# A change to a kernel

A Trainium2 kernel in raw Bass. Each change is traced through the code before it is run; then its result is given, and at the end why.

## The inputs

From the reference program:

~~~python
D_MODEL = 2048
BATCH = 1
SEQ = 512
DEPTH = 1
GRID_W = 64
CTX_LEN = 256
EPS = 1e-6
A_HEADS = 8
A_DK = 128
A_DV = 128
A_W = A_HEADS * A_DV
A_CONV = 5
A_CHUNK = 64
B_HEADS = 8
B_KV = 2
B_HD = 128
B_W = B_HEADS * B_HD
Q_BLOCK = 128
ROPE_THETA = 10000.0
CONV_CH = 2 * A_HEADS * A_DK + A_W
IN_COLS = 2 * A_HEADS * A_DK + 2 * A_W + 4 * A_HEADS + 2 * B_W + 2 * B_KV * B_HD + 2 * D_MODEL
kernel_name = 'hybrid_gdn_gqa_dit_block'
_drawn_inputs = setup_inputs
def setup_inputs(seed: int = 0) -> dict:
    key = jax.random.key(seed)
    ks = jax.random.split(key, 18)
    f32 = jnp.float32
    nrm = lambda k, shape, s: jax.random.normal(k, shape, f32) * s
    dt = jnp.exp(jax.random.uniform(ks[9], (DEPTH, 2, A_HEADS), f32,
                                    minval=float(np.log(1e-3)), maxval=float(np.log(1e-1))))
    return {
        'x': nrm(ks[0], (BATCH, SEQ, D_MODEL), 1.0),
        'c': nrm(ks[1], (BATCH, D_MODEL), 1.0),
        'ctx': nrm(ks[2], (BATCH, CTX_LEN, D_MODEL), 1.0),
        'c_ctx': nrm(ks[3], (D_MODEL,), 1.0),
        'w_mod': nrm(ks[4], (DEPTH, D_MODEL, 3 * D_MODEL), 0.5 * D_MODEL ** -0.5),
        'b_mod': nrm(ks[5], (DEPTH, 3 * D_MODEL), 0.01),
        'norm_w': 1.0 + nrm(ks[6], (DEPTH, D_MODEL), 0.02),
        'w_in': nrm(ks[7], (DEPTH, D_MODEL, IN_COLS), D_MODEL ** -0.5),
        'conv_w': nrm(ks[8], (DEPTH, A_CONV, CONV_CH), A_CONV ** -0.5),
        'a_log': jnp.log(jax.random.uniform(ks[10], (DEPTH, 2, A_HEADS), f32, minval=1.0, maxval=16.0)),
        'dt_bias': dt + jnp.log(-jnp.expm1(-dt)),
        'a_norm_w': 1.0 + nrm(ks[11], (DEPTH, A_DV), 0.02),
        'q_norm_w': 1.0 + nrm(ks[12], (DEPTH, B_HD), 0.02),
        'k_norm_w': 1.0 + nrm(ks[13], (DEPTH, B_HD), 0.02),
        'w_proj_a': nrm(ks[14], (DEPTH, A_W, D_MODEL), A_W ** -0.5),
        'w_proj_b': nrm(ks[15], (DEPTH, B_W, D_MODEL), B_W ** -0.5),
        'w_out': nrm(ks[16], (DEPTH, D_MODEL, D_MODEL), D_MODEL ** -0.5),
    }
def setup_inputs(seed=0):
    import zlib
    import numpy as np
    out = dict(_drawn_inputs(seed))
    spreads = {}
    factors = {'ctx': 5.595,
     'c_ctx': 4.62,
     'b_mod': 8.0,
     'norm_w': 8.0,
     'a_log': 2.847,
     'a_norm_w': 8.0,
     'q_norm_w': 8.0,
     'k_norm_w': 8.0}
    for name, (base, spread) in spreads.items():
        noise = np.random.default_rng([zlib.crc32(name.encode()), seed]).standard_normal(out[name].shape)
        drawn = base * np.exp(spread * noise) if base else spread * noise
        out[name] = __import__('jax').numpy.asarray(drawn.astype(out[name].dtype))
    for name, factor in factors.items():
        out[name] = (out[name] * factor).astype(out[name].dtype)
    return out
~~~

## The kernel

This version passes the check below. Parts that the changes do not touch are left out, as marked.

~~~python
from contextlib import ExitStack
import numpy as np
import concourse.bass as bass
from concourse import mybir
P = 128
DM = 2048
SEQ = 512
CTX = 256
TOK = SEQ + CTX
HEADS = 8
CONV = 5
KV = 2
HD = 128
KT = DM // P
LT = SEQ // P
CT = CTX // P
# ... lines 17 to 22 stand in the diff
COL_BQ, COL_BKV, COL_BZ, COL_BR = 4128, 5152, 5664, 6688
IDENT, LE, GE, GT, LT_, ONES, EYE32, NEG32 = 0, 128, 256, 384, 512, 640, 768, 800
SEL = NEG32 + 64
NCONST = SEL + 8
QUARTERS = 1.5 * 2 ** 21
def shape_constants():
    a = np.arange(P)
    t, i = a[:, None], a[None, :]
    parts = [t == i, t <= i, t >= i, t > i, t < i, np.ones((P, P), bool)]
    r, j = (a % 32)[:, None], np.arange(32)[None, :]
    parts.append(r == j)
    parts.append(-1.0 * (r > j))
    parts.append(-1.0 * (r < j))
    parts.append(t % 32 == np.arange(8)[None, :])
    consts = np.concatenate(parts, axis=1).astype(np.float32)
    assert consts.shape == (P, NCONST)
# ... lines 39 to 81 left out
        at = [n for n, p in enumerate(pieces) if p["g"] == gi]
# ... lines 83 to 87 left out
    at, end = {}, 0
# ... lines 89 to 126 left out
def build(nc, x, c, ctx, c_ctx, w_mod, b_mod, norm_w, w_in, conv_w, a_log, dt_bias, a_norm_w, q_norm_w,
# ... lines 128 to 130 left out
    GROUPS, PIECES = projection_plan()
    UNITS, PAIRS, AT_KK, KK_END, N_SLOTS = scan_plan()
    N_UNITS, N_LAT = len(UNITS), sum(u["lat"] for u in UNITS)
    NP = len(PIECES)
# ... lines 135 to 139 left out
    PAS = [gi for gi, g in enumerate(GROUPS) if g["kind"] == "pa"]
    G_BKV = G_AB + 1
    GATES = [gi for gi, g in enumerate(GROUPS) if g["kind"] == "gate"]
    BQS = [gi for gi, g in enumerate(GROUPS) if g["kind"] == "bq"]
    OUTS = [gi for gi, g in enumerate(GROUPS) if g["kind"] == "out"]
    N_GATE0 = GROUPS[GATES[0]]["first"]
    N_BQ0 = GROUPS[BQS[0]]["first"]
    N_PA0 = GROUPS[PAS[0]]["first"]
    N_MERGE0 = GROUPS[PAS[-1]]["last"] + 1
    N_OUT0 = GROUPS[OUTS[0]]["first"]
    N_FIN = N_GATE0 + 1 + -(-KK_END // 4)
    assert N_FIN + 15 <= N_BQ0, N_FIN - N_BQ0
    whole = [p["kind"] in ("mod", "ab") for p in PIECES]
    parts_made = np.cumsum([not w for w in whole]).tolist()
    SPLIT = [n for n in range(NP) if not whole[n]]
    mods_made = np.cumsum([p["kind"] == "mod" for p in PIECES]).tolist()
    MOD_AT = [n for n in range(NP) if PIECES[n]["kind"] == "mod"]
# ... lines 157 to 163 stand in the diff
    LOADS = []
    for n in range(NP):
        if n not in EARLY_AT and n != BRIDGE:
            LOADS.append(n)
        LOADS += [MOD_AT[m] + 1 for m in EARLY if n == MOD_AT[m - 8]]
        LOADS += [BRIDGE] * (n == MOD_AT[58])
    assert sorted(LOADS) == list(range(NP))
    RING_AT = [n for n in range(NP) if PIECES[n]["kind"] != "mod"]
    MODG = [dict(k0=2 * (q // 4), nk=2, col=2 * DM + 512 * (q % 4), width=512, kind="mod") for q in range(32)]
    MODG_AT = [N_FIN + r for r in (1, 2, 3, 4, *range(7, 11), *(11 + 2 * (i // 3) + (i % 3 == 2) for i in range(24)))]
    assert MODG_AT[-1] < GROUPS[BQS[0]]["last"]
    X_AT = [1 + 2 * t for t in range(NT)]
    COLS_AT = [g["last"] + 2 for g in MODS[:-1]] + [MODS[-1]["last"]]
    MODV_AT = [n + 1 for n in COLS_AT]
    H_AT = [max(MODV_AT[gi], X_AT[-1] + 6) for gi, g in enumerate(MODS) if g["scale"]]
# ... lines 179 to 190 stand in the diff
    def at(name, shape, off, dt=f32):
        return nc.alloc_sbuf_tensor_at(name, shape, dt, offset=base + off)
    consts = at("consts", [P, NCONST], A_CONST)
    beyond = [at(f"beyond{d}", [P, P], A_MASKS + 512 * d) for d in (0, 1)]
    small_top = [A_SMALL]
    def small(name, shape):
        n = int(np.prod(shape[1:])) * 4
        n = (n + 31) // 32 * 32
        t = at(name, shape, small_top[0])
        small_top[0] += n
        assert small_top[0] <= A_RING, small_top[0] - A_RING
        return t
    cols = small("cols", [P, 97])
    convw = small("convw", [P, 120])
    stat = small("stat", [P, 16])
    beta = small("beta", [P, NT * 16])
    betar = beta
    off_wrow = small_top[0]
    gdec = small("gdec", [P, NT * 16])
    crow = small("crow", [P, NT * 16])
    ngr = small("ngr", [P, NT * 16])
    off_dec = small_top[0]
    DEC = small("decays", [P, NT * 2, 3, 8])
    rk = small("rk", [P, 48])
    rq = small("rq", [P, 32])
    alog = small("alog", [P, 16])
    dtb = small("dt_bias_rows", [P, 16])
    sc2 = small("silu_c", [P, KT, 2])
    wrow = at("w_rows", [P, 256], off_wrow)
    ssq_o = at("ssq_o", [P, 32], off_dec)
# ... lines 221 to 229 stand in the diff
    raw_mod = [at(f"w_raw_mod{i}", [P, 1024], a) for i, a in enumerate(A_MODS)]
    RING_MOD = len(raw_mod)
    hc_hi = at("hc_hi", [P, KT, CTX], A_C, f32r)
    hc_lo = at("hc_lo", [P, KT, CTX], A_C + 16384, f32r)
    xnT = at("xnT", [P, KT, TOK], A_G)
    A_X = [A_G + 49152, A_G + 57344, A_H + 8192, A_H + 16384, A_H + 40960, A_H + 49152]
    xt = [at(f"x_rows{t}", [P, DM], a) for t, a in enumerate(A_X)]
    junk = at("junk", [P, DM], A_T)
    rows = at("rows", [97, P], A_T + 8192)
    crows = at("conv_rows", [120, P], A_T + 8704)
    modv = at("mod_vec", [P, 2, KT, 2], A_T + 9216)
    mrow = at("mod_rows", [P, 512], A_T + 9728)
    G_Q, G_K, G_V, G_O = A_G, A_G + 16384, A_G + 32768, A_G + 49152
    qT = at("qT", [P, HEADS, SEQ], G_Q)
    kTl = at("kT_latent", [P, HEADS, SEQ], G_K)
    vl = at("v_latent", [P, LT, 1024], G_V)
# ... lines 246 to 280 left out
    gsum_all = at("gate_sums", [P, DM], A_H + 22528)
    pa_gate = [at(f"pa_gates{i}", [P, 512], A_H + 53248 + 2048 * i) for i in range(2)]
    pa_out = [at(f"pa_stage{i}", [P, 512], A_H + 57344 + 2048 * i) for i in range(2)]
    sqj = at("square_out", [P, P], A_T + 12288)
    q_hi = at("att_q_hi", [P, HEADS, SEQ], A_H, f32r)
    q_lo = at("att_q_lo", [P, HEADS, SEQ], G_V + 16384, f32r)
    k_hi = at("att_k_hi", [P, KV, TOK], A_H + 16384, f32r)
    k_lo = [at(f"att_k_lo{kv}", [P, TOK], (A_H + 30720, A_MASKS)[kv], f32r) for kv in range(KV)]
    v_hl = at("att_v", [P, NT, 512], A_C + 16384, f32r)
    pt_hi = at("probsT_hi", [P, NT, SEQ], A_H + 34816, f32r)
    pt_lo_a = at("probsT_lo_a", [P, 4, SEQ], A_T, f32r)
    pt_lo_b = at("probsT_lo_b", [P, 2, SEQ], G_V + 12288, f32r)
    pt_lo_c = at("probsT_lo_c", [P, NT, SEQ], A_H, f32r)
    atmp = [at(f"a_tmp{i}", [P, 512], A_C + 2048 * i) for i in range(2)]
    probs = [at(f"probs{i}", [P, TOK], A_H + 47104 + 3072 * i) for i in range(2)]
# ... lines 296 to 298 left out
    btmp = at("b_tmp", [P, 512], A_H + 63488)
# ... lines 300 to 305 left out
    m_hi = at("m_hi", [P, KT, SEQ], A_H, f32r)
    m_lo = at("m_lo", [P, KT, SEQ], A_H + 32768, f32r)
# ... lines 308 to 321 left out
    with ExitStack() as stack:
        PS = stack.enter_context(nc.psum_tensor("psum", [P, 8 * 512], f32))
        sems = {}
        def S(name):
            if name not in sems:
                sems[name] = stack.enter_context(nc.semaphore(name))
            return sems[name]
        def bank(b, n=512, off=0):
# ... lines 330 to 340 left out
        def v_of(head, tile):
            t = vl[:, tile] if tile < LT else vc[:, tile - LT]
            return t[:, head * P:(head + 1) * P]
        HALF_BLOCKS = [[(64 * b + 32 * d, 64 * b + 32 * (1 - d)) for b in (0, 1)] for d in (0, 1)]
        def unit_col(d, tile, head):
            return tile * 16 + d * 8 + head
        def src_of(p):
            w = {"pa": w_proj_a, "merge": w_proj_b, "out": w_out, "mod": w_mod}.get(p["kind"], w_in)
            return w[0, p["k0"] * P:(p["k0"] + p["nk"]) * P, p["col"]:p["col"] + p["width"]].rearrange(
                "(t p) n -> p t n", p=P)
        def part(t, p):
            return t[:, 0:p["nk"] * p["width"]]
        def part3(t, p):
            return part(t, p).rearrange("p (t n) -> p t n", n=p["width"])
        def raw_of(n):
            if PIECES[n]["kind"] == "mod":
# ... lines 357 to 363 stand in the diff
                eng.wait_ge(S("mod_evac"), gi - 1)
            if g["kind"] == "conv" and gi - G_CONV0 >= 2:
                eng.wait_ge(S("conv_raw"), 2 * (gi - G_CONV0 - 1))
            if g["kind"] == "ab":
                eng.wait_ge(S("v_evac"), 8)
            if g["kind"] == "bkv":
                eng.wait_ge(S("conv_raw"), 24)
            if g["kind"] == "gate":
                k = GATES.index(gi)
                if k < 2:
                    eng.wait_ge(S("kv_evac"), 2 * k + 2)
                else:
                    eng.wait_ge(S("gate_evac"), 2 * (k - 1))
                if k >= GATES_FIRST:
                    eng.wait_ge(S("bq_evac"), LT)
            if g["kind"] == "bq":
# ... lines 380 to 405 left out
        def _(sp):
# ... lines 407 to 438 left out
            def scan_transfers(kk):
                for u in UNITS:
                    i = u["i"]
                    if kk == u["at"] + 2:
                        sp.wait_ge(S("k_rows"), i + 1)
                        sp.dma_start(kr_scr[i], KR[:].rearrange("p d u n -> p d (u n)")).then_inc(S("k_rows_out"), 16)
                    if kk == u["at"] + 4:
                        for d in (0, 1):
                            sp.wait_ge(S("L"), 2 * i + d + 1)
                        sp.dma_start(l_scr[i], LL[:].rearrange("p d u n -> p d (u n)")).then_inc(S("l_out"), 16)
                    if kk == u["at"] + 8:
                        sp.wait_ge(S("diagonal"), i + 1)
                        sp.dma_start(block_in[i].rearrange("e p j -> p e j"),
                                     DIAG[:].rearrange("p d u j -> p (d u) j")).then_inc(S("block_in"), 16)
                    if u["lat"] and kk == u["at"] + 6:
                        for d in (0, 1):
                            sp.wait_ge(S("scoresT"), 2 * u["li"] + d + 1)
                        sp.dma_start(at_scr[u["li"]], AT[:].rearrange("p d u n -> p d (u n)")).then_inc(
                            S("scores_out"), 16)
                if kk == PAIRS[0]["at"] - 9:
                    sp.wait_ge(S("diagonal"), N_UNITS)
                    sp.wait_ge(S("l_out"), 16 * N_UNITS)
                    load_L(0)
                    sp.wait_ge(S("k_rows_out"), 16 * N_UNITS)
                    load_k_rows(0)
                if kk == PAIRS[0]["at"] - 7:
                    sp.wait_ge(S("block_in"), 16 * N_UNITS)
                    load_unit(0)
                    sp.wait_ge(S("scores_out"), 16 * N_LAT)
                for p, pr in enumerate(PAIRS[:-1]):
                    after = PAIRS[p + 1]
                    if kk == pr["at_correct5"] + 1:
                        load_unit(p + 1)
                    if kk == pr["at_couple6"] + 1:
                        load_L(p + 1)
                    if after["lat"] and kk == pr["at_z"] + 2:
                        load_scores(p + 1)
                    if not after["last"] and kk == pr["at_z"] + 3:
                        load_k_rows(p + 1)
            sp.dma_start(consts[:], consts_in).then_inc(S("const_in"), 16)
            for n in LOADS:
                p = PIECES[n]
                if p["kind"] == "mod":
                    m = mods_made[n] - 1
# ... lines 483 to 489 stand in the diff
                    else:
                        sp.wait_ge(S("w_hi"), parts_made[before])
                        sp.wait_ge(S("w_lo"), parts_made[before])
# ... lines 493 to 499 stand in the diff
            for i in range(4):
                sp.wait_ge(S(f"out_dma{i}"), 16 * 3)
                sp.wait_ge(S(f"out_last{i}"), 16)
        @block.gpsimd
        def _(pool):
            pool.wait_ge(S("rows_in"), 80)
            for t in range(NT):
                if t >= 2:
                    pool.wait_ge(S(f"x_in{t % 2}"), 16 * (t // 2))
                src = x[0, t * P:(t + 1) * P, :] if t < LT else ctx[0, (t - LT) * P:(t - LT + 1) * P, :]
                pool.dma_start(xt[t][:], src).then_inc(S(f"x_in{t % 2}"), 16)
            pool.dma_start(alog[:], a_log[0].rearrange("d h -> (d h)").partition_broadcast(P)).then_inc(S("alog_in"), 16)
            pool.dma_start(dtb[:], dt_bias[0].rearrange("d h -> (d h)").partition_broadcast(P)).then_inc(S("alog_in"), 16)
            pool.wait_ge(S("h_lo"), 2 * KT)
            for i in range(2):
                pool.memset(rawc[i][:], 0.0).then_inc(S("zeroed"), 1)
            pool.wait_ge(S("prep"), 6)
            pool.dma_start(cum_scr, cumT[:]).then_inc(S("cum_out"), 16)
            pool.wait_ge(S("cum_out"), 16)
            pool.wait_ge(S("w_used"), N_GATE0)
# ... lines 520 to 609 left out
            def modg_load(q):
                if q >= 2:
                    pool.wait_ge(S("modg_used"), 2 * (q - 1))
                pool.dma_start(part3(raw_modg[q % 2], MODG[q]), src_of(MODG[q])).then_inc(S(f"modg_in{q % 2}"), 16)
# ... lines 614 to 645 left out
            pool.wait_ge(S("w_used"), N_PA0)
# ... lines 647 to 666 left out
                gates_load(m)
            for j in range(3):
                for t in range(LT):
                    pool.wait_ge(S("out_ready"), 4 * j + t + 1)
                    pool.dma_start(out[0, t * P:(t + 1) * P, 512 * j:512 * j + 512], ost[t][:]).then_inc(
                        S(f"out_dma{t}"), 16)
        @block.scalar
        def _(act):
            link = [0]
            def ln(ins):
                link[0] += 1
                ins.then_inc(S("act_chain"), 1)
                act.wait_ge(S("act_chain"), link[0])
            def hi_part(n):
                if n >= NP or whole[n]:
                    return
# ... lines 683 to 691 stand in the diff
                    act.wait_ge(S("x_ssq"), t)
                act.activation(junk[:], xt[t][:], ACT.Square, accum_out=stat[:, t:t + 1]).then_inc(S("x_ssq"), 1)
            def x_std(t):
                act.wait_ge(S("x_var"), t + 1)
                act.activation(stat[:, 8 + t:9 + t], stat[:, t:t + 1], ACT.Sqrt).then_inc(S("x_std"), 1)
            def x_columns(t):
                for q4 in range(4):
                    n = 4 * t + q4
                    act.wait_ge(S("xt_ready"), n + 1)
                    act.activation(xnT[:, 4 * q4:4 * q4 + 4, t * P:(t + 1) * P], bank4(n % 4), ACT.Copy).then_inc(
                        S("xt_evac"), 1)
            def h_hi_parts(j):
                for k in range(4 * j, 4 * j + 4):
                    act.wait_ge(S("h_ready"), k + 1)
                    act.activation(h_hi[:, k, :], xnT[:, k, 0:SEQ], ACT.Copy)
                    act.activation(hc_hi[:, k, :], xnT[:, k, SEQ:TOK], ACT.Copy).then_inc(S("h_hi"), 1)
            def conv_raw(ci):
                it = ITEMS[ci]
                g = CONVS[it["g"]]
                act.wait_ge(S("w_used"), g["last"] + 1)
# ... lines 712 to 716 left out
                lat = act.activation(rawc[ci % 2][:, 2:2 + SEQ], bank(b0 + it["j"]), ACT.Copy)
                if it["what"] == "q":
                    lat.then_inc(S("conv_raw"), 1)
                else:
                    act.activation(rawc[ci % 2][:, 518:774], bank(b0 + 2, 256, 256 * it["j"]), ACT.Copy).then_inc(
# ... lines 722 to 736 left out
            def prepare(slot):
                k, u = slot["kind"], UNITS[slot["item"]]
                i = u["i"]
                if k == "kt":
# ... lines 741 to 743 left out
                    for d in (0, 1):
                        for w in range(4):
                            h = 4 * u["half"] + w
                            ins = act.activation(KR[:, d, w, :], bank4(7)[:, w, :], ACT.Copy,
# ... lines 748 to 767 left out
            def diagonal_blocks(p):
                for d in (0, 1):
# ... lines 770 to 774 left out
                    for q in range(4):
                        act.activation(YY[d][32 * q:32 * q + 32, :, 32 * q:32 * q + 32], YC[d][32 * q:32 * q + 32],
                                       ACT.Copy)
                    for q in (2 * d, 2 * d + 1):
                        c = 32 * (q % 2)
                        ins = act.activation(X64[32 * q:32 * q + 32, :, c:c + 32], XC[d][32 * q:32 * q + 32], ACT.Copy)
                    ins.then_inc(S("diag"), 1)
            def scan(slot):
# ... lines 783 to 785 left out
                for d in (0, 1):
                    ps = bank4(4 + 2 * d + slot["i"] % 2)
                    done = S(f"gd{d}")
                    if k == "correct6":
                        act.wait_ge(S(f"gy{d}"), slot["pair"] + 1)
                        for u in range(4):
                            col = unit_col(d, pr["tiles"][d], 4 * pr["half"] + u)
                            ins = act.activation(YY[d][:, u, :], YY[d][:, u, :], ACT.Copy, scale=betar[:, col:col + 1])
                        ins.then_inc(done, 1)
                    elif k == "z":
                        act.wait_ge(S(f"gp{d}"), slot["i"] + 1)
                        act.activation(ZZ[d][:], ps, ACT.Copy).then_inc(done, 1)
            def bq_rows(j):
                act.wait_ge(S("w_used"), GROUPS[BQS[j]]["last"] + 1)
                act.wait_ge(S("a_lo"), HEADS)
                act.wait_ge(S("gsum_spill"), 64)
                for t in range(LT):
                    act.activation(bqr[:, t, 512 * j:512 * j + 512], bank(4 * j + t), ACT.Copy).then_inc(S("bq_evac"), 1)
            spills = [0]
            def gate_rows(n, j):
# ... lines 806 to 811 left out
                if j == 0:
                    act.wait_ge(S("w_used"), n)
# ... lines 814 to 841 left out
            for n in range(N_PA0):
                if n == N_GATE0:
                    act.wait_ge(S("conv_done"), 24)
                    act.wait_ge(S("prep"), 5)
                    for t in range(NT):
                        if t < NT - 1:
                            act.wait_ge(S("kv_rows_mm"), t + 1)
                        else:
                            act.wait_ge(S("w_used"), GROUPS[G_BKV]["last"] + 1)
                        act.activation(kvst[t][:], bank(t), ACT.Copy).then_inc(S("kv_evac"), 1)
                for m in range(NP):
                    if SPLIT_AT[m] == n:
                        hi_part(m)
# ... lines 855 to 861 left out
                for gi, g in enumerate(MODS):
                    if n == g["last"] + 1:
                        act.wait_ge(S("w_used"), n)
                        if gi:
                            act.wait_ge(S("mod_cols_mm"), gi)
                        act.activation(mrow[:], bank(6 + gi % 2), ACT.Copy).then_inc(S("mod_rows"), 1)
# ... lines 868 to 890 left out
                if 7 <= r < 11:
                    for h in (2 * (r - 7), 2 * (r - 7) + 1):
                        act.wait_ge(S("a_tmp"), h + 1)
                        act.activation(a_hi[:, h, :], atmp[h % 2][:], ACT.Copy).then_inc(S("a_hi"), 1)
# ... lines 895 to 907 left out
                if n == GROUPS[G_BKV]["first"] + 4:
                    act.wait_ge(S("w_used"), GROUPS[G_AB]["last"] + 1)
                    act.wait_ge(S("conv_done"), 24)
                    act.activation(ab_c[:, 0:SEQ], bank(6), ACT.Copy)
                    act.activation(ab_c[:, SEQ:TOK], bank(7, 256, 256), ACT.Copy).then_inc(S("ab_cols"), 1)
                if n == GROUPS[G_BKV]["first"] + 5:
# ... lines 914 to 917 left out
                    act.wait_ge(S("prep"), 1)
# ... lines 919 to 922 left out
                    act.wait_ge(S("prep"), 3)
# ... lines 924 to 930 left out
                if n == N_GATE0:
# ... lines 932 to 942 left out
            def q_columns(h, b):
                act.wait_ge(S("qt_ready"), h + 1)
                act.activation(q_hi[:, h, :], bank(b), ACT.Copy).then_inc(S("qt_evac"), 1)
            act.wait_ge(S("w_used"), N_PA0)
            act.wait_ge(S("kt_ready"), 2)
            act.activation(k_hi[:, 0, :], PS[:, 2048:2048 + TOK], ACT.Copy)
            act.activation(k_hi[:, 1, 512:TOK], bank(5, 256, 256), ACT.Copy).then_inc(S("kt_evac"), 1)
            q_columns(0, 6)
            act.activation(k_hi[:, 1, 0:512], bank(7), ACT.Copy).then_inc(S("kt_evac"), 1)
            gate_rows(N_PA0, 0)
            gate_rows(N_PA0, 1)
            def att_exp(i):
                act.wait_ge(S("negmax"), i + 1)
                if i >= 2:
                    act.wait_ge(S("pt_ready"), i - 1)
                act.activation(probs[i % 2][:], PS[:, (i % 2) * 1024:(i % 2) * 1024 + TOK], ACT.Exp,
                               bias=nmax[:, i:i + 1], scale=HD ** -0.5, accum_out=rsum[:, i:i + 1]).then_inc(
                    S("exp_done"), 1)
            att_exp(0)
# ... lines 962 to 968 stand in the diff
                    att_exp(i + 1)
                if qt == 0 and h >= 1:
                    act.wait_ge(S("pv_done"), h)
                act.wait_ge(S("pt_ready"), i + 1)
                act.activation(pt_hi[:, :, qt * P:(qt + 1) * P],
                               PS[:, 2048:2048 + TOK].rearrange("p (t n) -> p t n", t=NT), ACT.Copy).then_inc(
                    S("pt_evac"), 1)
                if i == 1:
                    act.activation(v_hl[:, :, 0:256], kvr[:, :, 256:512], ACT.Copy).then_inc(S("kt_evac"), 1)
# ... lines 978 to 989 stand in the diff
                        act.wait_ge(S("m_tmp"), m + 1)
                        act.activation(m_hi[:, m, :], mtmp[2 * (m % 2)][:], ACT.Copy).then_inc(S("m_hi"), 1)
        @block.vector
        def _(dve):
            link = [0]
            def ln(ins):
                link[0] += 1
                ins.then_inc(S("dve_chain"), 1)
                dve.wait_ge(S("dve_chain"), link[0])
            def lo_part(n):
                if n >= NP or whole[n]:
# ... lines 1001 to 1007 stand in the diff
            dve.wait_ge(S("const_in"), 16)
            for d, m in enumerate((GE, LE)):
                dve.tensor_scalar(beyond[d][:], consts[:, m:m + P], -1.0, -1e30, ALU.add, ALU.mult).then_inc(S("beyond"), 1)
            dve.wait_ge(S("rowsT"), 1)
            dve.tensor_copy(cols[:], bank(0, 97)).then_inc(S("cols"), 1)
            def x_var(t):
                dve.wait_ge(S("x_ssq"), t + 1)
                dve.tensor_scalar(stat[:, t:t + 1], stat[:, t:t + 1], 1.0 / DM, EPS, ALU.mult, ALU.add).then_inc(
                    S("x_var"), 1)
            def x_norm(t):
                dve.wait_ge(S("x_std"), t + 1)
                ln(dve.reciprocal(stat[:, 8 + t:9 + t], stat[:, 8 + t:9 + t]))
                dve.tensor_scalar(xt[t][:], xt[t][:], stat[:, 8 + t:9 + t], None, ALU.mult).then_inc(
                    S("xn"), 1)
            def mod_columns(gi):
# ... lines 1023 to 1184 left out
            def out_rows(j):
                if j < 3:
                    dve.wait_ge(S("w_used"), GROUPS[OUTS[j]]["last"] + 1)
# ... lines 1188 to 1266 left out
            def modg_sums(q):
# ... lines 1268 to 1270 left out
                a, w = gsum[q % 4], part3(raw_modg[q % 2], MODG[q])
# ... lines 1272 to 1278 left out
            for n in range(N_PA0):
                for m in range(NP):
                    if SPLIT_AT[m] == n:
                        lo_part(m)
# ... lines 1283 to 1336 left out
                if n == GROUPS[G_BKV]["first"] + 5:
# ... lines 1338 to 1345 left out
                    dve.tensor_tensor(ab_t[1][:], ab_t[0][:], ab_t[1][:], ALU.min).then_inc(S("prep"), 1)
# ... lines 1347 to 1362 left out
                    dve.tensor_tensor(ab_t[1][:], gdec[:], ab_t[0][:], ALU.subtract).then_inc(S("prep"), 1)
                    dve.wait_ge(S("item_pe"), 24)
                    ln(dve.tensor_scalar(rk[:], bank(7, 48), EPS, None, ALU.add))
                    dve.tensor_scalar(rq[:], bank(7, 32, 48), EPS, None, ALU.add).then_inc(S("prep"), 1)
# ... lines 1367 to 1374 left out
                if n == GROUPS[G_BKV]["first"] + 7:
                    dve.wait_ge(S("prep_mm"), 2)
                    dve.tensor_copy(gdec[:].rearrange("p (t d h) -> p t d h", d=2, h=8),
                                    bank(6, NT * 16, NT * 48).rearrange("p (t d h) -> p t d h", d=2, h=8)).then_inc(
                        S("prep"), 1)
                    dve.wait_ge(S("prep"), 4)
# ... lines 1381 to 1386 left out
                    dve.tensor_tensor(DEC[:, :, 1, :], DEC[:, :, 1, :], alpha[:].rearrange("p (a h) -> p a h", h=8),
                                      ALU.mult).then_inc(S("prep"), 1)
                    dve.wait_ge(S("prep_mm"), 3)
                    dve.tensor_copy(cumT[:], bank(7, P, 128)[0:NT * 16]).then_inc(S("prep"), 1)
# ... lines 1391 to 1409 left out
            def pa_gated(m):
                dve.wait_ge(S("w_used"), N_PA0 + m + 1)
# ... lines 1412 to 1435 left out
            dve.tensor_tensor(k_lo[1][:, 512:TOK], bank(5, 256, 256), k_hi[:, 1, 512:TOK].bitcast(f32),
                              ALU.subtract).then_inc(S("att_lo"), 1)
            att_max(0)
            for i in range(32):
                dve.wait_ge(S("exp_done"), i + 1)
                ln(dve.reciprocal(rsum[:, i:i + 1], rsum[:, i:i + 1]))
                dve.tensor_scalar(probs[i % 2][:], probs[i % 2][:], rsum[:, i:i + 1], None, ALU.mult).then_inc(
                    S("p_norm"), 1)
                if i:
                    pt_lo_part(i - 1)
                if i < 31:
                    att_max(i + 1)
                if i % 4 == 2 and i // 4 < 7:
                    q_lo_part(i // 4 + 1, 6)
                if i % 4 == 1 and i >= 5:
                    b_gated(i // 4 - 1)
# ... lines 1452 to 1458 stand in the diff
                    dve.wait_ge(S("kt_evac"), 3)
# ... lines 1460 to 1471 stand in the diff
                        dve.tensor_copy(grow[:, 512 * q:512 * q + 512], bank(4 + q)).then_inc(S("grow_evac"), 1)
                e = n - N_MERGE0
                if e >= 2 and e % 2 == 0 and e // 2 <= 8:
                    j = e // 2 - 1
                    for m in (2 * j, 2 * j + 1):
                        dve.wait_ge(S("w_used"), n)
                        dve.wait_ge(S(f"gates_in{m % 4}"), 32 * (m // 4 + 1))
                        if m >= 2:
                            dve.wait_ge(S("m_lo"), m - 1)
                        t0, t1 = mtmp[2 * (m % 2)], mtmp[2 * (m % 2) + 1]
                        dve.tensor_tensor(t1[:], bank(2 * (j % 4) + m % 2), gsig[m % 4][:, 1, :], ALU.mult).then_inc(
                            S("m_psum"), 1)
                        dve.wait_ge(S("m_psum"), m + 1)
                        dve.tensor_tensor(t0[:], gsig[m % 4][:, 0, :], t1[:], ALU.add).then_inc(S("m_tmp"), 1)
                    for m in (2 * j, 2 * j + 1):
                        dve.wait_ge(S("m_hi"), m + 1)
# ... lines 1488 to 1493 left out
        def _(pe):
# ... lines 1495 to 1622 left out
                            ins = pe.matmul(ps[:, u, :], YY[d][:, u, :], RR[d][:, u, :], start=True, stop=True)
                        elif k == "qs":
                            ins = pe.matmul(ps[:, u, :], qT[:, h, tile * P:(tile + 1) * P], SS[:, d, h, :], start=True, stop=True)
                        elif k == "az":
                            ins = pe.matmul(ps[:, u, :], AT[:, d, u, :], ZZ[d][:, u, :], start=True, stop=True)
                        elif k == "kz":
                            ins = pe.matmul(ps[:, u, :], KR[:, d, u, :], ZZ[d][:, u, :], start=True, stop=True)
                    ins.then_inc(S(f"gp{d}"), 1)
            def piece(n, halves=(0, 1), ks=None):
                p = PIECES[n]
                gi = p["g"]
                g = GROUPS[gi]
                first, last = n == g["first"], n == g["last"]
                ins = None
                kind = p["kind"]
                if kind == "pa":
# ... lines 1639 to 1645 stand in the diff
                    if 1 in halves:
                        ins.then_inc(S("w_used"), 1)
                    return
                if first and (not ks or ks[0] == 0):
                    accs_free_needed(pe, gi)
                if whole[n]:
                    place, loaded, count = raw_of(n)
                    pe.wait_ge(loaded, count)
                    if kind == "ab":
                        for dst, parts in ((bank(6), (h_hi, h_lo)), (bank(7, 256, 256), (hc_hi, hc_lo))):
                            for k0 in range(0, KT, 4):
                                for v, h_ in enumerate(parts):
                                    for q in range(4):
                                        ins = pe.matmul(dst[32 * q:32 * q + 32], part3(place, p)[:, k0 + q, :],
                                                        h_[:, k0 + q, :].bitcast(f32), start=k0 == 0 and v == 0,
                                                        stop=k0 == KT - 4 and v == 1)
                        ins.then_inc(S("w_used"), 1)
                        return
                    b0 = 6 + gi % 2
                    if first and gi < 2:
                        pe.wait_ge(S("rows_zero"), gi + 1)
                    for kk in range(p["nk"]):
                        k = p["k0"] + kk
                        c0 = 32 * (k % 4)
                        ins = pe.matmul(bank(b0)[c0:c0 + 2], sc2[:, k, :], part3(place, p)[:, kk, :],
                                        start=k < 4, stop=k >= KT - 4)
                    ins.then_inc(S("w_used"), 1)
# ... lines 1673 to 1679 stand in the diff
                            k = p["k0"] + kk
                            if t < LT:
                                l = (h_hi[:, k, t * P:(t + 1) * P], h_lo[:, k, t * P:(t + 1) * P])
                            else:
                                l = (hc_hi[:, k, (t - LT) * P:(t - LT + 1) * P], hc_lo[:, k, (t - LT) * P:(t - LT + 1) * P])
                            ins = three(bank(t), l, (wh[:, kk, :], wl[:, kk, :]), False, kk == p["nk"] - 1)
                        ins.then_inc(S("kv_rows_mm") if t < NT - 1 else S("w_used"), 1)
                    return
                if gi == BQS[0] and first:
                    for pair in ((0, 1), (2, 3)):
                        if pair[0]:
                            pe.wait_ge(S("gate_evac"), 2 * GATES_FIRST)
                        for kk in range(p["nk"]):
                            k = p["k0"] + kk
                            for t in pair:
                                ins = three(bank(t), (h_hi[:, k, t * P:(t + 1) * P], h_lo[:, k, t * P:(t + 1) * P]),
                                            (wh[:, kk, :], wl[:, kk, :]), kk == 0, False)
                    ins.then_inc(S("w_used"), 1)
                    return
                if n == NP - 1:
                    b0 = 4 * (g["j"] % 2)
                    for t in range(LT):
                        for kk in range(p["nk"]):
                            k = p["k0"] + kk
                            ins = three(bank(b0 + t), (m_hi[:, k, t * P:(t + 1) * P], m_lo[:, k, t * P:(t + 1) * P]),
                                        (wh[:, kk, :], wl[:, kk, :]), False, kk == p["nk"] - 1)
                        ins.then_inc(S("last_rows"), 1)
                    return
                for kk in ks or range(p["nk"]):
# ... lines 1709 to 1714 left out
                    if kind in ("conv", "gate", "merge"):
                        src = (h_hi, h_lo)
                        b0 = 3 * ((gi - G_CONV0) % 2)
                        if kind == "gate":
                            b0 = 2 * (GATES.index(gi) % 2)
                        if kind == "merge":
                            src = (b_hi, b_lo)
                            b0 = 2 * (g["j"] % 4)
                            if g["j"] == 0:
                                pe.wait_ge(S("b_lo"), k + 1)
                        for j in (0, 1):
                            w = (wh[:, kk, j * P:(j + 1) * P], wl[:, kk, j * P:(j + 1) * P])
                            ins = three(bank(b0 + j), w, (src[0][:, k, :], src[1][:, k, :]), st, sp_)
                        if kind == "conv" and g["what"] != "q":
                            for j in (0, 1):
                                w = (wh[:, kk, j * P:(j + 1) * P], wl[:, kk, j * P:(j + 1) * P])
                                ins = three(bank(b0 + 2, 256, 256 * j), w, (hc_hi[:, k, :], hc_lo[:, k, :]),
                                            st and j == 0, sp_, shared=True)
                        if kind == "gate":
# ... lines 1734 to 1740 stand in the diff
                                    prepare(s)
                                else:
                                    scan(s)
                    elif kind in ("bkv", "bq", "out"):
                        b0 = {"out": 4 * (g.get("j", 0) % 2), "bq": 4 * g.get("half", 0)}.get(kind, 0)
                        for t in range(NT if kind == "bkv" else LT):
                            if kind == "out":
                                l = (m_hi[:, k, t * P:(t + 1) * P], m_lo[:, k, t * P:(t + 1) * P])
                            elif t < LT:
                                l = (h_hi[:, k, t * P:(t + 1) * P], h_lo[:, k, t * P:(t + 1) * P])
                            else:
                                l = (hc_hi[:, k, (t - LT) * P:(t - LT + 1) * P], hc_lo[:, k, (t - LT) * P:(t - LT + 1) * P])
                            ins = three(bank(b0 + t), l, (wh[:, kk, :], wl[:, kk, :]), st, sp_)
                if kind != "gate" and kk == p["nk"] - 1:
                    ins.then_inc(S("w_used"), 1)
            def q_transposes(h, b):
# ... lines 1757 to 1768 left out
            for n in range(N_PA0):
                if n == N_PA0 - 1:
# ... lines 1771 to 1808 left out
                if n == GROUPS[G_BKV]["first"] + 6:
                    pe.wait_ge(S("prep"), 2)
# ... lines 1811 to 1820 left out
                if n == GROUPS[G_BKV]["first"] + 7:
                    pe.wait_ge(S("prep"), 4)
                    pe.transpose(bank(7, P, 128)[0:NT * 16], gdec[:], ident).then_inc(S("prep_mm"), 1)
            def scores(i):
# ... lines 1825 to 1833 left out
                q = tuple(part[:, h, qt * P:(qt + 1) * P] for part in (q_hi, q_lo))
# ... lines 1835 to 1850 left out
            for i in range(32):
                h, qt = divmod(i, 4)
                half_first = i == 0 or qt == 3
                if half_first:
                    piece(N_PA0 + i // 2, (i % 2,))
# ... lines 1856 to 1863 left out
                if not half_first:
                    piece(N_PA0 + i // 2, (i % 2,))
# ... lines 1866 to 1872 left out
                ins.then_inc(S("pt_ready"), 1)
            piece(N_MERGE0)
            values(HEADS - 1)
            for n in range(N_MERGE0, NP):
                if n > N_MERGE0:
                    piece(n)
                if n == N_MERGE0 + 1:
                    pe.wait_ge(S("pt_lo"), 32)
                    pe.wait_ge(S("b_tmp"), HEADS)
                    pe.wait_ge(S("pa_mul"), 16)
                    pe.wait_ge(S("gsum_in"), 16)
                    for q in range(4):
                        pe.matmul(bank(4 + q), ones, gsum_all[:, 512 * q:512 * q + 512], start=True, stop=True).then_inc(
                            S("grow_mm"), 1)
INPUTS = ["x", "c", "ctx", "c_ctx", "w_mod", "b_mod", "norm_w", "w_in", "conv_w", "a_log", "dt_bias", "a_norm_w",
          "q_norm_w", "k_norm_w", "w_proj_a", "w_proj_b", "w_out"]
# ... lines 1889 to 1895 stand in the diff
    out = nc.dram_tensor("out_dram", (1, SEQ, DM), mybir.dt.float32, kind="ExternalOutput").ap()
    build(nc, *args, out)
    return run_bass_kernel_spmd(nc, [arrays], core_ids=[0]).results[0]["out_dram"]
~~~

## The check

Each version is built for the chip and then run in the instruction-level simulator with its race detector on. The run must end, and the outputs must be finite and agree with the reference within bounds. A version can fail by a data race, a semaphore race, a deadlock, NaN or inf, wrong values, a read of memory that it has not written, or a refusal by the build. The simulator fills memory that was never written with NaN and refuses most reads of bytes that still belong to an earlier tile.

## Change 1, to the kernel above

~~~diff
--- before.py
+++ after.py
@@ -17,6 +17,7 @@
 NT = LT + CT
 EPS = 1e-6
 GRID_W = 64
+SPLITS = 3
 ROPE_THETA = 10000.0
 COL_AQ, COL_AK, COL_AV, COL_AZ = 0, 1024, 2048, 3072
 COL_AB = 4096
@@ -157,7 +158,7 @@
     EARLY_AT = [MOD_AT[m] + 1 for m in EARLY]
     BRIDGE = MOD_AT[63] + 1
     BEFORE_LAST = {MOD_AT[63]: (BRIDGE, 0)} | {MOD_AT[m - 6 + 2 * kk]: (MOD_AT[m] + 1, kk) for m in EARLY for kk in range(3)}
-    SPLIT_AT = [n - 1 for n in range(NP)]
+    SPLIT_AT = [n - 2 if n > MOD_AT[-1] + 3 else n - 1 for n in range(NP)]
     for m in EARLY:
         SPLIT_AT[MOD_AT[m] + 1] = MOD_AT[m - 8]
     SPLIT_AT[BRIDGE] = MOD_AT[59]
@@ -179,12 +180,12 @@
     H_PARTS_AT = [a + 1 for a in H_AT[:-1]] + [H_AT[-1]]
     def slots_at(n, q):
         return AT_KK.get(4 * (n - N_GATE0 - 1) + q, []) if N_GATE0 < n < N_BQ0 else []
-    base = 16512
+    base = 4224
     A_CONST, A_SMALL, A_RING = 0, 6688, 11104
     A_MASKS = 4 * NCONST
     A_X64 = A_MASKS + 1024
     assert A_X64 + 1024 <= A_SMALL
-    A_H = A_RING + 24576
+    A_H = A_RING + 12288 * SPLITS
     A_C = A_H + 65536
     A_G = A_C + 32768
     A_T = A_G + 65536
@@ -221,9 +222,9 @@
     ssq_a = at("ssq_a", [P, 44], off_dec + 128)
     nmax = at("neg_max", [P, 32], off_dec + 320)
     rsum = at("row_sum", [P, 32], off_dec + 448)
-    raw = [at(f"w_raw{i}", [P, 1024], A_RING + 4096 * i) for i in range(2)]
-    whi = [at(f"w_hi{i}", [P, 1024], A_RING + 8192 + 4096 * i, f32r) for i in range(2)]
-    wlo = [at(f"w_lo{i}", [P, 1024], A_RING + 16384 + 4096 * i, f32r) for i in range(2)]
+    raw = [at(f"w_raw{i}", [P, 1024], A_RING + 4096 * i) for i in range(SPLITS)]
+    whi = [at(f"w_hi{i}", [P, 1024], A_RING + 4096 * (SPLITS + i), f32r) for i in range(SPLITS)]
+    wlo = [at(f"w_lo{i}", [P, 1024], A_RING + 4096 * (2 * SPLITS + i), f32r) for i in range(SPLITS)]
     h_hi = at("h_hi", [P, KT, SEQ], A_H, f32r)
     h_lo = at("h_lo", [P, KT, SEQ], A_H + 32768, f32r)
     A_MODS = [A_H + 24576, A_H + 28672, A_H + 57344, A_H + 61440, A_C + 12288, A_C + 28672]
@@ -357,7 +358,7 @@
                 m = mods_made[n] - 1
                 return raw_mod[m % RING_MOD], S(f"w_in_mod{m % RING_MOD}"), 16 * (m // RING_MOD + 1)
             r = n - mods_made[n]
-            return raw[r % 2], S(f"w_in{r % 2}"), 16 * (r // 2 + 1)
+            return raw[r % SPLITS], S(f"w_in{r % SPLITS}"), 16 * (r // SPLITS + 1)
         def accs_free_needed(eng, gi):
             g = GROUPS[gi]
             if g["kind"] == "mod" and gi >= 2:
@@ -483,7 +484,7 @@
                     before = MOD_AT[m - RING_MOD] if m >= RING_MOD else None
                 else:
                     r = n - mods_made[n]
-                    before = RING_AT[r - 2] if r >= 2 else None
+                    before = RING_AT[r - SPLITS] if r >= SPLITS else None
                 if before is not None:
                     if whole[before]:
                         sp.wait_ge(S("w_used"), before + 1)
@@ -493,7 +494,7 @@
                 place, loaded, _ = raw_of(n)
                 sp.dma_start(part3(place, p), src_of(p)).then_inc(loaded, 16)
                 for q in range(4):
-                    scan_transfers(4 * (n - 3 - N_GATE0 - 1) + q)
+                    scan_transfers(4 * (n - 4 - N_GATE0 - 1) + q)
             for t in range(LT):
                 sp.wait_ge(S("out_ready"), 12 + t + 1)
                 sp.dma_start(out[0, t * P:(t + 1) * P, 1536:2048], ost[t][:]).then_inc(S(f"out_last{t}"), 16)
@@ -683,9 +684,9 @@
                 p, i = PIECES[n], parts_made[n] - 1
                 place, loaded, count = raw_of(n)
                 act.wait_ge(loaded, count)
-                if i >= 2:
-                    act.wait_ge(S("w_used"), SPLIT[i - 2] + 1)
-                act.activation(part(whi[i % 2], p), part(place, p), ACT.Copy).then_inc(S("w_hi"), 1)
+                if i >= SPLITS:
+                    act.wait_ge(S("w_used"), SPLIT[i - SPLITS] + 1)
+                act.activation(part(whi[i % SPLITS], p), part(place, p), ACT.Copy).then_inc(S("w_hi"), 1)
             def x_square(t):
                 act.wait_ge(S(f"x_in{t % 2}"), 16 * (t // 2 + 1))
                 if t > 0:
@@ -962,7 +963,7 @@
             for i in range(32):
                 h, qt = divmod(i, 4)
                 if i % 2 == 0:
-                    hi_part(N_PA0 + i // 2 + 1)
+                    hi_part(N_PA0 + i // 2 + 2)
                 if qt == 2 and h < 7:
                     q_columns(h + 1, 6)
                 if i < 31:
@@ -978,12 +979,12 @@
                 if qt == 1 and h >= 1:
                     act.wait_ge(S("b_tmp"), h)
                     act.activation(b_hi[:, h - 1, :], btmp[:], ACT.Copy).then_inc(S("b_hi"), 1)
-            hi_part(N_MERGE0 + 1)
+            hi_part(N_MERGE0 + 2)
             act.wait_ge(S("b_tmp"), HEADS)
             act.activation(b_hi[:, HEADS - 1, :], btmp[:], ACT.Copy).then_inc(S("b_hi"), 1)
             for n in range(N_MERGE0, NP):
                 if n > N_MERGE0:
-                    hi_part(n + 1)
+                    hi_part(n + 2)
                 j = n - N_MERGE0 - 2
                 if j >= 0 and j % 2 == 0 and j // 2 < 8:
                     for m in (j, j + 1):
@@ -1001,7 +1002,7 @@
                     return
                 p, i = PIECES[n], parts_made[n] - 1
                 dve.wait_ge(S("w_hi"), i + 1)
-                dve.tensor_tensor(part(wlo[i % 2], p), part(raw_of(n)[0], p), part(whi[i % 2], p).bitcast(f32),
+                dve.tensor_tensor(part(wlo[i % SPLITS], p), part(raw_of(n)[0], p), part(whi[i % SPLITS], p).bitcast(f32),
                                   ALU.subtract).then_inc(S("w_lo"), 1)
             for b in (6, 7):
                 dve.memset(bank(b), 0.0).then_inc(S("rows_zero"), 1)
@@ -1452,7 +1453,7 @@
                 if i % 2:
                     pa_gated(i // 2)
                 else:
-                    lo_part(N_PA0 + i // 2 + 1)
+                    lo_part(N_PA0 + i // 2 + 2)
                 if i % 4 == 1 and i >= 5:
                     b_lo_part(i // 4 - 1)
                 if i == 2:
@@ -1460,12 +1461,12 @@
                     dve.tensor_tensor(v_hl[:, :, 256:512], kvr[:, :, 256:512], v_hl[:, :, 0:256].bitcast(f32),
                                       ALU.subtract).then_inc(S("att_lo"), 1)
             pt_lo_part(31)
-            lo_part(N_MERGE0 + 1)
+            lo_part(N_MERGE0 + 2)
             b_gated(HEADS - 1)
             b_lo_part(HEADS - 1)
             for n in range(N_MERGE0, NP):
                 if n > N_MERGE0:
-                    lo_part(n + 1)
+                    lo_part(n + 2)
                 if n == N_MERGE0 + 2:
                     for q in range(4):
                         dve.wait_ge(S("grow_mm"), q + 1)
@@ -1639,7 +1640,7 @@
                     if 0 in halves:
                         accs_free_needed(pe, gi)
                         pe.wait_ge(S("w_lo"), parts_made[n])
-                    wh, wl = (part3(w[(parts_made[n] - 1) % 2], p) for w in (whi, wlo))
+                    wh, wl = (part3(w[(parts_made[n] - 1) % SPLITS], p) for w in (whi, wlo))
                     for half in halves:
                         for kk in range(4 * half, 4 * half + 4):
                             ins = three(bank(7), (wh[:, kk, :], wl[:, kk, :]), (a_hi[:, kk, :], a_lo[:, kk, :]), kk == 0, kk == 7)
@@ -1673,7 +1674,7 @@
                     return
                 i = parts_made[n] - 1
                 pe.wait_ge(S("w_lo"), i + 1)
-                wh, wl = part3(whi[i % 2], p), part3(wlo[i % 2], p)
+                wh, wl = part3(whi[i % SPLITS], p), part3(wlo[i % SPLITS], p)
                 if kind == "bkv" and last:
                     for t in range(NT):
                         for kk in range(p["nk"]):
@@ -1734,7 +1735,7 @@
                             if kk == p["nk"] - 1:
                                 ins.then_inc(S("w_used"), 1)
                             if n == N_GATE0 + 1 and kk == 0:
-                                pe.wait_ge(S("prep"), 5)
+                                pe.wait_ge(S("prep"), 6)
                                 pe.wait_ge(S("kv_evac"), NT)
                             for s in slots_at(n, kk):
                                 if "item" in s:
@@ -1889,7 +1890,7 @@
 def kernel(**inputs):
     import concourse.bacc as bacc
     from concourse.bass_utils import run_bass_kernel_spmd
-    nc = bacc.Bacc("TRN2", target_bir_lowering=False, num_devices=1)
+    nc = bacc.Bacc("TRN2", target_bir_lowering=False, num_devices=1, dynamic_dma_scratch_size=4096)
     arrays = {f"{name}_dram": np.ascontiguousarray(inputs[name]) for name in INPUTS}
     arrays["consts_dram"], arrays["rope_dram"] = shape_constants()
     args = [nc.dram_tensor(name, a.shape, mybir.dt.float32, kind="ExternalInput").ap() for name, a in arrays.items()]
~~~

### Trace

1. Hunks in order.
   - `SPLITS = 3` is added.
   - `SPLIT_AT` becomes n-2 for n > MOD_AT[-1]+3.
   - `base` goes 16512 to 4224, and `A_H` becomes A_RING + 36864.
   - `raw`, `whi`, `wlo` get three slots each.
   - `raw_of` uses semaphores w_in0..w_in2 and counts r//3+1.
   - The SP load guard becomes `RING_AT[r - SPLITS]`, and `scan_transfers` uses n-4.
   - `hi_part` and `lo_part` use i%3, `hi_part` with guard SPLIT[i-3], and both are called one piece further ahead in the attention, merge and out phases.
   - PE indexes i%3, and its wait at N_GATE0+1 goes from prep 5 to prep 6.
   - Bacc gets `dynamic_dma_scratch_size=4096`.

2. Space. The old A_H is 11104+24576 = 35680, absolute 16512+35680 = 52192. The new A_H is 11104+36864 = 47968, absolute 4224+47968 = 52192. Everything defined from A_H upward keeps its absolute address, so the top of memory does not move. Consts, small tensors and ring move down 12288 bytes. The ring covers offsets 11104..47968: raw to 23392, whi to 35680, wlo to 47968, exactly nine times 4096. 4224 is 4096+128, as 16512 was 16384+128, so the same 128 bytes stay above the scratch. 4224 is a multiple of 32.

3. Smaller scratch: can the Pool queue's descriptors overflow it? The Trainium skill's DMA page puts the rings on two groups of 16 partitions with 16-byte descriptors. 16 × 4096 / 16 gives 4096 per side, or 256 per engine. An x load has 128 rows, about 9 per engine. A `modg_load` has 256 runs, about 17 per engine. `cum_scr` is 96 rows. The visible transfers fit. Pool transfers in lines 520-609 are left out.

4. Ring of raw. r=0,1,2 load with no guard. r=3 waits w_hi and w_lo to reach `parts_made` of RING_AT[0], both readers of raw[0]. Each w_in semaphore has one transfer outstanding, because the hi part of r-3 waited for its count first. When r-3 is an ab piece, `whole[before]` selects w_used. The slot is closed on both branches.

5. Ring of whi and wlo. ACT writes whi[i%3] after w_used ≥ SPLIT[i-3]+1. DVE writes wlo[i%3] after w_hi ≥ i+1, which carries the same fact. PE reads both after w_lo ≥ i+1, with the same modulus in the pa branch and in the general one.

6. Coverage of the splits. In the loop over range(N_PA0), the last trip n = N_PA0-1 splits N_PA0+1. In attention, i=0 gives N_PA0+2 and i=30 gives N_PA0+17 = N_MERGE0+1. Next comes N_MERGE0+2, then n+2 from N_MERGE0+3 upward; NP and NP+1 return early. At the transition, MOD_AT[-1]+2 goes at +1, while +3 and +4 both go at +2 in ascending m. EARLY and BRIDGE keep their overrides. Every piece that is not whole is split once, in order, on both engines.

7. Could ACT block a producer that PE needs? At trip k the old guard was w_used ≥ (k+1-2)+1 = k. The new one is (k+2-3)+1 = k. At attention i both give N_PA0+i//2, and in the merge loop both give n. An ab predecessor also gives w_used ≥ n-2 = k for load n. No wait became later relative to the trip.

8. SP transfers. After load N+4 SP handles the slots of piece N. That load waits for the split of N+1, now at trip N-1. The next load, N+5, is needed at trip N+3; formerly load N+4 was needed at trip N+3. The distance is unchanged, so no cycle is formed. For the last slots, in N_FIN-1, load N_FIN+3 exists.

9. The w_lo wait formerly also told PE that DVE had finished trip n-2; now it covers only n-3. Which bank reuse rested on that? For N_GATE0+1 the lo part moves to trip N_GATE0-1, the trip that copies cumT out of bank 7, and it runs before that copy. A slot's PE write to bank 7 would be unordered with the read. `pe.wait_ge(S("prep"), 6)` closes it: the cumT copy increments prep last, after DEC at 5. That copy waits prep_mm 3, and PE issues its transpose at `G_BKV["first"] + 7` after prep 4. This comes before N_GATE0+1 in PE order, so no cycle appears.

10. ACT counterpart at the same piece: the kv evacuation at trip N_GATE0 is no longer implied by w_hi. `pe.wait_ge(S("kv_evac"), NT)` covers it, and the first two gate groups wait `2 * k + 2` of kv_evac. The first bq piece waits gate_evac before banks 2 and 3.

11. Pa pieces write bank 7. Piece N_PA0+m never had `pa_gated(m-1)` behind its w_lo: the old split was at i=2m-2, that evacuation at i=2m-1. Its protection must therefore be another wait, in the left-out part of `accs_free_needed`, and it is unaffected by this shift.

12. N_MERGE0 writes banks 0 and 1, read by exp and max of i=30. Its split moves to i=28. PE has already transposed probs 31, made by DVE at i=31 after exp_done 32, so those reads are over.

13. Merge group 2 starts at N_MERGE0+4 in banks 4 and 5. These hold the `grow_mm` results that DVE copies at n = N_MERGE0+2. The old lo part for +4 ran at trip +3, after the copy. The new one runs at trip +2, before it. Does anything else order them? The copies increment `grow_evac`, a dedicated semaphore, but its waiter is in the left-out part. PE's merge guard in lines 380-405 is not printed, so this stays open and unproved.

14. Later reuse has margin. Group 3 (banks 6, 7) starts at +6, with its split at +4, after +2. Group 4 starts at +8, and the bank 0,1 evacuation is at e=2. Out piece +16+q reads m made at e=2q+2, and its split is at 14+q; for q=7 that is 16 against 21. Out group 0's banks are cleared by e=12, before e=14.

15. Weighing. Slots, counts, addresses and trip distances all agree, and the one implicit order visibly lost at the gate is restored by prep 6. The riskiest new access is the PE write of slots into bank 7 at N_GATE0+1, closed by `pe.wait_ge(S("prep"), 6)`. What remains is the group 2 write against the grow copy, a possible data race if no unseen wait uses grow_evac, and the smaller scratch for unseen Pool transfers. The printed lines show no failure, so a pass is forecast.

Verdict before the run: it passes the check (chance of passing: 77 in 100).

### Result

The version passed the check. It also gave the right result on a Trainium2 chip.

## Why change 1 passed

A near version failed with a data race:

~~~text
PsumBankConflict: PSUM bank conflict (core 0): PE WRITE(psum) and the earlier DVE READ(psum) both use PSUM bank 7, partitions 0-31, and nothing orders them: the earlier instruction is DVE instruction #325 and engine PE is only synchronized with DVE instructions through #324.
Prior Instruction I-5189 : DVE TensorCopy wait:S[prep_mm]>=3 out=[dt.float32@cumT_146_set:[[128, 96], [1, 128]]] in=[dt.float32@psum_set+3712:[[4096, 96], [1, 128]]]  update:S[prep]++1
[cut]
~~~

From that version to this one:

~~~diff
--- before.py
+++ after.py
@@ -1736,5 +1736,5 @@
                                 ins.then_inc(S("w_used"), 1)
                             if n == N_GATE0 + 1 and kk == 0:
-                                pe.wait_ge(S("prep"), 5)
+                                pe.wait_ge(S("prep"), 6)
                                 pe.wait_ge(S("kv_evac"), NT)
                             for s in slots_at(n, kk):
~~~

The weakest place is PE's first slot work in piece `N_GATE0 + 1`, which, with a wait for only prep 5, could write PSUM bank 7 while DVE still reads `cumT` from it.

Before the change, the low split of that piece ran in DVE trip `N_GATE0`, after the copy in trip `GROUPS[G_BKV]["first"] + 7`, which is `N_GATE0 - 1`. PE's `pe.wait_ge(S("w_lo"), i + 1)` therefore covered the copy, and waiting for prep 5 was enough. With `n - 2` in `SPLIT_AT`, the split runs at the top of trip `N_GATE0 - 1`, ahead of the copy, so `w_lo` no longer covers it.

The prep increments are min 1, subtract 2, rq 3, gdec copy 4, DEC 5, cumT copy 6. `pe.wait_ge(S("prep"), 6)` now orders the read.

The near version waits for 5. Its message names the TensorCopy into `cumT` as DVE #325, reading psum+3712 = 7*512+128, with PE synchronized only through #324, likely the DEC multiply. The message does not print the PE instruction; it is likely the first bank 7 write of a slot.

The deciding rule is in the message and in the Trainium skill's PSUM page: two engines must not touch one bank and quadrant unordered. This version passed the checker and gave the right result on the chip. The near version on a chip: not run.

The trace in hindsight. The forecast was right. Step 9 decided it: it found that `w_lo` now covers one trip less and closed bank 7 with prep 6. The split trips, the addresses 52192 and 47968, and the ring sizes recount correctly.

Steps 3, 11 and 13 rest partly on left-out lines. The pass settles for the checker that the merge group 2 write is ordered after the grow copy, though the line that orders it is not printed. It settles the same for the `pa` pieces on bank 7. The smaller scratch served the unseen Pool transfers in the chip run that gave the right result. The possible second fault of step 13 is not in the passing version.

To carry over. When a producer's work is moved a trip earlier in its engine's queue, list each bank access that a consumer's wait on it covered only by queue order. Check that a wait, such as one on the access's own increment at its recounted value, now covers it.
